# A change to a kernel

A Trainium2 kernel in raw Bass. Each change is traced through the code before it is run; then its result is given, and at the end why.

## The inputs

From the reference program:

~~~python
D_MODEL = 1024
BATCH = 1
SEQ = 256
DEPTH = 2
MEM_LEN = 256
POOL_WIDTH = D_MODEL // 2
POOL_GROUPS = 4
POOL_WINDOWS = (2, 4, 8, 16)
POOL_GROUP_IN = POOL_WIDTH // POOL_GROUPS
POOL_GROUP_OUT = D_MODEL // POOL_GROUPS
CONV_WIDTH = D_MODEL // 2
CONV_KERNEL = 31
IN_COLS = POOL_WIDTH + 2 * CONV_WIDTH + 2 * D_MODEL
N_XHEADS = 4
XHEAD_DIM = D_MODEL // N_XHEADS
D_FF = 2816
N_EXPERTS = 8
TOP_K = 2
N_DENSE = (DEPTH + 1) // 2
N_MOE = DEPTH // 2
EPS = 1e-6
kernel_name = "hybrid_pool_conformer_xattn_moe_trunk"
_drawn_inputs = setup_inputs
def setup_inputs(seed: int = 0) -> dict:
    key = jax.random.key(seed)
    ks = iter(jax.random.split(key, 32))
    f32 = jnp.float32
    def w(shape, fan_in):
        return jax.random.normal(next(ks), shape, f32) * (fan_in ** -0.5)
    def gain(shape):
        return 1.0 + 0.01 * jax.random.normal(next(ks), shape, f32)
    def bias(shape):
        return 0.01 * jax.random.normal(next(ks), shape, f32)
    return {
        "x": jax.random.normal(next(ks), (BATCH, SEQ, D_MODEL), f32),
        "mem": jax.random.normal(next(ks), (BATCH, MEM_LEN, D_MODEL), f32),
        "g_mix": gain((DEPTH, D_MODEL)),
        "w_in": w((DEPTH, D_MODEL, IN_COLS), D_MODEL),
        "w_pool": w((DEPTH, POOL_GROUPS, POOL_GROUP_IN, POOL_GROUP_OUT), POOL_GROUP_IN),
        "pool_scale": 1.0 + 0.02 * jax.random.normal(next(ks), (DEPTH, D_MODEL), f32),
        "w_dw": w((DEPTH, CONV_KERNEL, 1, CONV_WIDTH), CONV_KERNEL),
        "b_dw": bias((DEPTH, CONV_WIDTH)),
        "conv_ln_g": gain((DEPTH, CONV_WIDTH)),
        "conv_ln_b": bias((DEPTH, CONV_WIDTH)),
        "w_conv_out": w((DEPTH, CONV_WIDTH, D_MODEL), CONV_WIDTH),
        "w_mix_out": w((DEPTH, D_MODEL, D_MODEL), D_MODEL),
        "g_xattn": gain((DEPTH, D_MODEL)),
        "g_mem": gain((DEPTH, D_MODEL)),
        "w_xq": w((DEPTH, D_MODEL, D_MODEL), D_MODEL),
        "w_xkv": w((DEPTH, D_MODEL, 2 * D_MODEL), D_MODEL),
        "w_xo": w((DEPTH, D_MODEL, D_MODEL), D_MODEL),
        "g_ffn": gain((DEPTH, D_MODEL)),
        "w_ffn_gu": w((N_DENSE, D_MODEL, 2 * D_FF), D_MODEL),
        "w_ffn_down": w((N_DENSE, D_FF, D_MODEL), D_FF),
        "w_router": w((N_MOE, D_MODEL, N_EXPERTS), D_MODEL),
        "b_router": bias((N_MOE, N_EXPERTS)),
        "w_moe_gu": w((N_MOE, N_EXPERTS, D_MODEL, 2 * D_FF), D_MODEL),
        "w_moe_down": w((N_MOE, N_EXPERTS, D_FF, D_MODEL), D_FF),
        "g_final": gain((D_MODEL,)),
    }
def setup_inputs(seed=0):
    import zlib
    import numpy as np
    out = dict(_drawn_inputs(seed))
    spreads = {}
    factors = {'g_mix': 3.067,
     'conv_ln_g': 6.317,
     'conv_ln_b': 4.026,
     'g_xattn': 8.0,
     'g_mem': 8.0,
     'g_final': 185.002,
     'g_ffn': 8.0,
     'b_router': 64.0}
    for name, (base, spread) in spreads.items():
        noise = np.random.default_rng([zlib.crc32(name.encode()), seed]).standard_normal(out[name].shape)
        drawn = base * np.exp(spread * noise) if base else spread * noise
        out[name] = jnp.asarray(drawn.astype(out[name].dtype))
    for name, factor in factors.items():
        out[name] = (out[name] * factor).astype(out[name].dtype)
    return out
~~~

## The kernel

This version passes the check below. Parts that the changes do not touch are left out, as marked.

~~~python
import math
from contextlib import ExitStack
import concourse.bass as bass
from concourse import mybir
F32 = mybir.dt.float32
F32R = mybir.dt.float32r
I32 = mybir.dt.int32
ALU = mybir.AluOpType
ACT = mybir.ActivationFunctionType
X_AXIS = mybir.AxisListType.X
P = 128
EPS = 1e-6
UNIT = 2048
# ... lines 14 to 27 stand in the diff
        self.of = {}
        self.before = {}
# ... lines 30 to 34 left out
        self.before[label], self.last[bank] = self.last[bank], label
# ... lines 36 to 70 left out
def trunk(nc, x, mem, g_mix, w_in, w_pool, pool_scale, w_dw, b_dw, conv_ln_g, conv_ln_b, w_conv_out,
# ... lines 72 to 74 left out
    S = x.shape[1]
# ... lines 76 to 78 left out
    CC = CW // P
# ... lines 80 to 92 left out
    NA = len(units)
    index = {u: n for n, u in enumerate(units)}
    MW = [1024, 1024, 512, 256]
# ... lines 96 to 103 left out
    NM = len(moe)
# ... lines 105 to 132 left out
        elif kind in ("mix", "xo") and j % 2 == 0:
# ... lines 134 to 208 left out
    with ExitStack() as ctx:
# ... lines 210 to 215 left out
        def share(*users):
            made = []
            for tensors in users:
                with ExitStack() as scope:
                    made += [scope.enter_context(nc.sbuf_tensor(n, s, d)) for n, s, d in tensors]
            names, size = "_".join(t[0] for t in users[0]), max(
                sum(math.prod(s[1:]) for n, s, d in tensors) for tensors in users)
# ... lines 223 to 232 stand in the diff
            nonlocal at
            at += n
            assert at <= RING_M * UNIT
            return arena[:, at - n:at]
# ... lines 237 to 241 left out
        pTl = kTl
# ... lines 243 to 255 left out
        sgc = pu[:, :, PPAD:PPAD + S]
# ... lines 257 to 262 stand in the diff
            [("MH", [P, KC * S], F32R), ("ML", [P, KC * S], F32R)],
            [("hThm", [P, D], F32R), ("hTlm", [P, D], F32R), ("early0", [P, D], F32), ("early1", [P, D], F32)],
            [("xT", [P, KC, S], F32)])
        SH, SL, ysb, sgm, yh, yl, upper_r, ones_r = share(
# ... lines 267 to 270 left out
        hTh, hTl, fin_gain = share([("hTh", [P, 2, S], F32R), ("hTl", [P, 2, S], F32R)],
# ... lines 272 to 348 left out
        hi_ready, lo_ready, unit_used = sem("hi_ready"), sem("lo_ready"), sem("unit_used")
# ... lines 350 to 396 left out
        def upto(turn, each, first):
            return turn * each + first
# ... lines 399 to 434 left out
        for i in range(NM):
# ... lines 436 to 438 left out
        def through(n):
            label = last_result(*units[n])
            return full(label) if label else (unit_used, used_at[n])
        def mthrough(i, turn):
            off, label = i // NM, moe_result(i % NM)
            if label:
# ... lines 445 to 450 stand in the diff
        views = ((pu, 0), (s1, 0), (s2, 1), (s1, 0), (s2, 1))
# ... lines 452 to 550 left out
        def width(n):
            return 1024 if n < NA and units[n][0] == "wpool" else UNIT
        block = ctx.enter_context(nc.Block())
        @block.sync
        def _(sp):
            sp.dma_start(xs[:, 0, :], x[0].rearrange("(t p) d -> p t d", p=P)[:, 0]).then_inc(x_in[0], 16)
            sp.dma_start(rows[0:DEPTH * KC, 0, :], g_mix.rearrange("l (k p) -> (l k) p", p=P)).then_inc(gmix_in, 16)
            sp.dma_start(wdst("a", 0)[:, 0:4], wsrc(*units[0])[:, 0:4]).then_inc(first_half, 16)
            sp.dma_start(wdst("a", 0)[:, 4:8], wsrc(*units[0])[:, 4:8]).then_inc(raw_landed[0], 16)
            sp.dma_start(wdst("b", 1), wsrc(*units[1])).then_inc(raw_landed[1], 16)
            r = DEPTH * KC
            for src in (g_xattn, g_mem, g_ffn, pool_scale, b_dw, conv_ln_g, conv_ln_b):
                v = src.rearrange("l (k p) -> (l k) p", p=P)
                sp.dma_start(rows[r:r + v.shape[0], 0, :], v).then_inc(rows_in, 16)
# ... lines 565 to 567 left out
            sp.dma_start(brow[:, :], b_router).then_inc(rows_in, 16)
            for n, (kind, L, j) in list(enumerate(units))[2:]:
                if n == 3:
                    sp.dma_start(mem_in, mem[0].rearrange("(t p) d -> p t d", p=P)).then_inc(mem_in_s, 16)
                if n >= RING_A:
                    sp.wait_ge(lo_ready, n - RING_A + 1)
                dst, src = wdst(kind, n % RING_A), wsrc(kind, L, j)
                if kind == "gu":
                    for s in range(2):
                        sp.dma_start(dst[:, :, s, :], src[:, :, s, :]).then_inc(raw_landed[n % RING_A], 16)
                else:
                    sp.dma_start(dst, src).then_inc(raw_landed[n % RING_A], 16)
            def load_expert_unit(e, i):
                kind, b, q = moe[i]
                s = i % RING_M
                if kind == "down":
                    w = w_moe_down[0].rearrange("e (b k p) n -> e b p k n", k=2, p=P)
                    src = w[bass.ds(e, 1), F0[b] // 256 + q].rearrange("o p k n -> (o p) k n")
                    sp.dma_start(wdst("down", s), src).then_inc(raw_landed[s], 16)
# ... lines 587 to 589 left out
                if kind == "gu":
                    ks = KC * 128 // fw
                    dst = raw[s].rearrange("p (k s f) -> p k s f", s=2, f=fw)
                    for h in range(2):
                        src = w[bass.ds(e, 1), :, ks * q:ks * q + ks, h, f0:f0 + fw].rearrange("o p k f -> (o p) k f")
                        sp.dma_start(dst[:, :, h, :], src).then_inc(raw_landed[s], 16)
                else:
                    h = 0 if kind == "g" else 1
                    src = w[bass.ds(e, 1), :, 2 * q:2 * q + 2, h, f0:f0 + fw].rearrange("o p k f -> (o p) k f")
                    sp.dma_start(raw[s].rearrange("p (k f) -> p k f", k=2), src).then_inc(raw_landed[s], 16)
            last_dense = {i: max(n for n in range(NA) if n % RING_A == i) for i in range(RING_A)}
            for i in (0, 3, 1, 4, 5, 2, *range(6, RING_M)):
                if i < RING_A:
                    sp.wait_ge(lo_ready, last_dense[i] + 1)
                elif i == RING_A:
                    sp.wait_ge(s_lo, CC * DEPTH)
                    sp.wait_ge(o_lo, 4 * DEPTH)
                load_expert_unit(0, i)
            def load_rows(e, turn, count=P):
                sp.wait_ge(g_lo, upto(turn, 2, 4))
                sp.dma_start(xg[0:count], xblock[bass.ds(e, 1), 0:count].rearrange("o p d -> (o p) d")
                             ).then_inc(xg_in, 16)
            def store_y(e, turn, count=P):
                sp.wait_ge(y_out, upto(turn, 2, 2))
                sp.dma_start(xblock[bass.ds(e, 1), 0:count].rearrange("o p d -> (o p) d"), ysb[0:count, :]
                             ).then_inc(y_stored, 16)
# ... lines 616 to 622 stand in the diff
                    load_rows(1, 0, rows_of(1))
            sp.wait_ge(order_ready, 1)
# ... lines 625 to 631 stand in the diff
                    if i == 22:
                        load_rows(turn + 1, turn, rows_of(turn + 1))
            sp.wait_ge(nit_ready, 1)
            n = sp.value_load(n_it[0:1, 0:1], min_val=NE - 1, max_val=2 * NE - 1)
# ... lines 636 to 649 stand in the diff
            sp.dma_start(fin_gain[:, :, :], g_final.rearrange("(o k p) -> o k p", o=1, p=P).to_broadcast([P, KC, P])
                         ).then_inc(gfin_in, 16)
            for r in range(1, 4):
                m, t = divmod(r, 2)
                sp.wait_ge(out_ready, r)
                sp.dma_start(out[0].rearrange("(t p) d -> p t d", p=P)[:, t, m * 512:m * 512 + 512],
                             xn[:, t, m * 512:m * 512 + 512]).then_inc(stored, 16)
            sp.wait_ge(stored, 4 * 16)
        LANDS = {"gu": 32}
        landed = [0] * RING_M
        dense_landed = []
        for n, (kind, L, j) in enumerate(units):
            landed[n % RING_A] += LANDS.get(kind, 16)
            dense_landed.append(landed[n % RING_A])
# ... lines 664 to 669 left out
        def _(pool):
# ... lines 671 to 838 left out
            pool.wait_ge(y_stored, upto(turn, 16, 16))
            pool.wait_ge(g_lo, upto(turn, 2, 4))
# ... lines 841 to 848 left out
        def _(act):
            a = nc.scalar
            def hi(n):
                if n >= NA:
                    i = n - NA
# ... lines 854 to 863 stand in the diff
                    ms = slice(m * 512, m * 512 + 512)
# ... lines 865 to 868 left out
            def norm_hi(kind, L, pieces=range(4)):
                N = norm_id(kind, L)
                for b in pieces:
                    act.wait_ge(*full(("norm", N, b)))
                    ps = bk(("norm", N, b))[:, :].rearrange("p (c s) -> p c s", c=2)
                    for c in range(2):
                        ins = a.activation(XH[:, 2 * b + c, :], ps[:, c, :], ACT.Copy,
# ... lines 876 to 890 left out
            def v_copies(L, m):
                for t in range(NT):
                    act.wait_ge(*full(("v", L, m, t)))
                    a.activation(v_sb[:, t, m * 512:m * 512 + 512], bk(("v", L, m, t))[:, :],
                                 ACT.Copy).then_inc(v_ready, 1)
# ... lines 896 to 902 left out
            def prob_hi(L, h):
                act.wait_ge(*full(("pT", L, h)))
                a.activation(pTh[:, 2 * h:2 * h + 2, :], bk(("pT", L, h))[:, :].rearrange("p (c s) -> p c s", c=2),
                             ACT.Copy).then_inc(p_hi, 1)
            def out_hi(L, h):
                act.wait_ge(*full(("pv", L, h)))
                a.activation(XH[:, 2 * h:2 * h + 2, :], bk(("pv", L, h))[:, :].rearrange("p (c s) -> p c s", c=2),
                             ACT.Copy).then_inc(o_hi, 1)
            def k_copy(L, j):
                act.wait_ge(*full(("k", L, j)))
                a.activation(kT[:, 2 * j:2 * j + 2, :], bk(("k", L, j))[:, :].rearrange("p (c s) -> p c s", c=2),
                             ACT.Copy).then_inc(kT_ready, 1)
            def copy_hi(out, in_, full_label, s):
                act.wait_ge(*full(full_label))
                a.activation(out, in_, ACT.Copy).then_inc(s, 1)
# ... lines 918 to 924 left out
            a.activation(WH[:, 0, 0:1024], raw[0][:, 0:1024], ACT.Copy).then_inc(hi_half, 1)
# ... lines 926 to 933 left out
            for n, (kind, L, j) in enumerate(units):
# ... lines 935 to 1044 left out
                if kind == "q":
                    act.wait_ge(*full(("q", L, j)))
                    a.activation(qTh[:, 2 * j:2 * j + 2, :],
                                 bk(("q", L, j))[:, :].rearrange("p (c s) -> p c s", c=2),
                                 ACT.Copy).then_inc(q_hi, 1)
# ... lines 1050 to 1065 left out
                if (kind, L, j) == ("xo", 1, 3):
# ... lines 1067 to 1069 left out
                    for t in range(NT):
                        a.activation(xn[:, t, :], xn[:, t, :], ACT.Copy, scale=rs[:, N, t:t + 1]).then_inc(xn_ready, 1)
# ... lines 1072 to 1080 left out
                if (kind, j) == ("gu", 2):
                    act.wait_ge(*full(("hT", L, 0)))
                    a.activation(hTh[:, :, :], bk(("hT", L, 0))[:, :].rearrange("p (c s) -> p c s", c=2),
                                 ACT.Copy).then_inc(hT_hi, 1)
                if kind == "down" and j < NB - 2:
                    act.wait_ge(*full(("hT", L, j + 1)))
                    a.activation(hTh[:, :, :], bk(("hT", L, j + 1))[:, :].rearrange("p (c s) -> p c s", c=2),
                                 ACT.Copy).then_inc(hT_hi, 1)
                if kind == "down" and j == NB - 2:
                    act.wait_ge(*full(("hT", L, j + 1)))
                    for t in range(NT):
                        if t:
                            act.wait_ge(hT_lo, NB)
                            act.wait_ge(*through(n))
                        ts = slice(t * P, t * P + P)
                        a.activation(hTh[:, :, ts],
                                     bk(("hT", L, j + 1))[:, :].rearrange("p (c s) -> p c s", c=2)[:, :, ts],
                                     ACT.Copy).then_inc(hT_hi, 1)
# ... lines 1099 to 1101 left out
            def gather_hi(banks, at_full):
                for b in banks:
                    act.wait_ge(*at_full(b))
                    for c in range(2):
                        ins = a.activation(XH[:, 2 * b + c, 0:P], gathered(b)[:, c, :], ACT.Copy,
                                           scale=gcol("ffn", 1, 2 * b + c))
                    ins.then_inc(g_hi, 1)
            gather_hi(range(4), lambda b: full(("gather", b)))
            act.wait_ge(route, ROUTE_DIFF)
# ... lines 1111 to 1116 stand in the diff
                act.wait_ge(*mfull(("rowsT", b), turn))
                w = HALF if light else P
                a.activation(XH[:, 4 * b:4 * b + 4, 0:w], rows_T(b)[:, :, 0:w], ACT.Copy).then_inc(g_hi, 1)
            def light_scalar(turn, nth):
                def hi_m(i):
# ... lines 1122 to 1129 stand in the diff
                def copy_u(b, h):
                    act.wait_ge(*mfull(("u", b, h), turn))
                    a.activation(early1[:, h * 512:h * 512 + 512], mbk(("u", b, h))[:, :], ACT.Copy).then_inc(half_copied, 1)
                def silu(b, h):
                    act.wait_ge(*folded("g", b, h, nth))
                    act.wait_ge(h_ready, upto(turn, MP, 2 * NB + before_block[b]))
                    w = min(MW[b], 512) // 2
                    a.activation(sgm[:, h * 512:h * 512 + w], mbk(("g", b, h))[:, 0:w], ACT.Silu).then_inc(silu_done, 1)
                def hT_hi_m(b):
                    for h in range(max(1, MW[b] // 512)):
# ... lines 1140 to 1174 stand in the diff
                    a.activation(early1[0:HALF, m * 512:m * 512 + 512], bank[3 + m][HALF:P, :], ACT.Copy
                                 ).then_inc(y_low, 1)
            def turn_scalar(turn, last, next_light=False):
                def hi_m(i):
                    if last and i >= NM:
                        return
# ... lines 1181 to 1188 stand in the diff
                    w = min(MW[b], 512)
                    a.activation(sgm[:, h * 512:h * 512 + w], mbk(("g", b, h))[:, 0:w], ACT.Silu).then_inc(silu_done, 1)
                def hT_hi_m(b):
                    for h in range(max(1, MW[b] // 512)):
                        act.wait_ge(*mfull(("hT", b, h), turn))
                        w = min(MW[b], 512)
# ... lines 1195 to 1202 stand in the diff
                        silu(b, 0)
                        silu(b, 1)
                    if kind == "gu" and q == MW[b] // 128 - 1:
                        silu(b, 0)
                    if (kind, b, q) == ("down", MB - 2, 0):
                        hT_hi_m(MB - 1)
                        if last:
                            act.wait_ge(*mfull(("rowsT", 0), turn))
                            a.activation(PT, bank[ROWS_BANK[0]][:, 0:S].rearrange("p (t s) -> p t s", t=NT),
                                         ACT.Copy).then_inc(PT_ready, 1)
# ... lines 1213 to 1216 left out
                    if (kind, b) == ("down", MB - 1):
                        act.wait_ge(y_stored, upto(turn, 16, 16))
                        for m in range(2):
                            act.wait_ge(*mfull(("y", m), turn))
                            if last:
                                a.activation(yh[:, m, :], bank[3 + m][:, :], ACT.Copy).then_inc(y_hi, 1)
# ... lines 1223 to 1229 stand in the diff
                else:
# ... lines 1231 to 1233 left out
            with act.Fori(LOOP_FROM, n) as it:
                act.wait_ge(tab_ready, it - (LOOP_FROM - 1))
                a.activation(cnts[:, 3:4], cnts[:, 2:3], ACT.Silu).then_inc(tab_ready, 1)
                turn_scalar(it, False)
# ... lines 1238 to 1242 left out
            a.activation(xn[:, 0, ms], xs[:, 0, ms], ACT.Copy, scale=rs[:, norm_id("final", 0), 0:1]
# ... lines 1244 to 1247 left out
        def _(dve):
            v = nc.vector
            dve.wait_ge(c_cnt0, 1 + CC)
# ... lines 1251 to 1266 stand in the diff
                                       ALU.add).then_inc(var_ready, 1)
# ... lines 1268 to 1282 left out
            def mix_lo(L, b):
# ... lines 1284 to 1287 left out
                v.scalar_tensor_tensor(XL[:, 0, :], bk(("norm", N, 0))[:, 0:S], gcol("mix", L, 0),
                                       XH[:, 0, :].bitcast(F32), ALU.mult, ALU.subtract).then_inc(first_lo, 1)
                dve.wait_ge(ht_hi, 4 * N + 1)
                v.scalar_tensor_tensor(XL[:, 1, :], bk(("chunk1", L))[:, 0:S], gcol("mix", L, 1),
                                       XH[:, 1, :].bitcast(F32), ALU.mult, ALU.subtract).then_inc(ht_lo, 1)
# ... lines 1293 to 1315 left out
            def query_lo(L, j):
                dve.wait_ge(q_hi, 4 * L + j + 1)
                b = bk(("q", L, j))[:, :].rearrange("p (c s) -> p c s", c=2)
                v.tensor_tensor((SH, SL)[j // 2][:, 2 * (j % 2):2 * (j % 2) + 2, :], b,
                                qTh[:, 2 * j:2 * j + 2, :].bitcast(F32), ALU.subtract).then_inc(qT_ready, 1)
            def prob_lo(L, h):
                dve.wait_ge(p_hi, 4 * L + h + 1)
                b = bk(("pT", L, h))[:, :].rearrange("p (c s) -> p c s", c=2)
                v.tensor_tensor(pTl[:, 2 * h:2 * h + 2, :], b, pTh[:, 2 * h:2 * h + 2, :].bitcast(F32),
                                ALU.subtract).then_inc(pT_ready, 1)
# ... lines 1326 to 1630 left out
            def gather_lo(banks, want):
                for b in banks:
                    dve.wait_ge(g_hi, want(b))
                    for c in range(2):
                        kk = 2 * b + c
                        ins = v.scalar_tensor_tensor(XL[:, kk, 0:P], gathered(b)[:, c, :], gcol("ffn", 1, kk),
                                                     XH[:, kk, 0:P].bitcast(F32), ALU.mult, ALU.subtract)
                    ins.then_inc(g_lo, 1)
            gather_lo((0, 1), lambda b: b + 1)
            gather_lo((2,), lambda b: b + 1)
# ... lines 1641 to 1646 stand in the diff
            dve.wait_ge(gate_pair, 1)
            v.tensor_tensor(m12[:, 7, :], m12[:, 3, :], m12[:, 6, :], ALU.mult).then_inc(gate_pair, 1)
            def rows_lo(b, turn, light):
                dve.wait_ge(g_hi, upto(turn, 2, 4 + b + 1))
                if light:
                    v.tensor_tensor(XH[:, 4 * b:4 * b + 4, HALF:P], rows_T(b)[:, :, 0:HALF],
                                    XH[:, 4 * b:4 * b + 4, 0:HALF].bitcast(F32), ALU.subtract).then_inc(g_lo, 1)
                else:
                    v.tensor_tensor(XL[:, 4 * b:4 * b + 4, 0:P], rows_T(b),
                                    XH[:, 4 * b:4 * b + 4, 0:P].bitcast(F32),
                                    ALU.subtract).then_inc(g_lo, 1)
# ... lines 1658 to 1665 stand in the diff
                    up = mbk(("g", b, h))[:, w:2 * w] if b == MB - 1 else mbk(("u", b, h))[:, 0:w]
                    dve.wait_ge(silu_done, upto(turn, MP, 2 * NB + piece[b, h] + 1))
                    dve.wait_ge(*folded("u", b, h, nth))
                    v.tensor_tensor(hhm[:, hs], sgm[:, hs], up, ALU.mult).then_inc(h_ready, 1)
                def hT_lo_m(b):
                    for h in range(max(1, MW[b] // 512)):
                        dve.wait_ge(hT_hi, upto(turn, MP, NB + 1 + piece[b, h] + 1))
                        ch = chunk_halves(b, h)
# ... lines 1674 to 1697 stand in the diff
                    ms = slice(m * 512, m * 512 + 512)
                    v.tensor_tensor(ysb[0:HALF, ms], bank[3 + m][0:HALF, :], early1[0:HALF, ms], ALU.add
                                    ).then_inc(y_out, 1)
            def turn_vector(turn, last, next_light=False):
                def lo_m(i):
# ... lines 1703 to 1710 stand in the diff
                        dve.wait_ge(hT_hi, upto(turn, MP, NB + 1 + piece[b, h] + 1))
                        v.tensor_tensor(hTlm[:, hs], mbk(("hT", b, h))[:, 0:min(MW[b], 512)], hThm[:, hs].bitcast(F32),
                                        ALU.subtract).then_inc(hT_lo, 1)
                def gated(b, h, label, up):
                    hs = slice(h * 512, h * 512 + min(MW[b], 512))
                    dve.wait_ge(silu_done, upto(turn, MP, 2 * NB + piece[b, h] + 1))
                    dve.wait_ge(*mfull(label, turn))
                    v.tensor_tensor(hhm[:, hs], sgm[:, hs], up, ALU.mult).then_inc(h_ready, 1)
                def add_early(p):
# ... lines 1720 to 1724 left out
                    if j >= NT:
                        dve.wait_ge(early_add, p - 2 * NT + 1)
# ... lines 1727 to 1734 stand in the diff
                        for h in range(2):
# ... lines 1736 to 1756 left out
                    if last and (kind, b) == ("down", MB - 1):
                        for m in range(2):
# ... lines 1759 to 1765 stand in the diff
                else:
# ... lines 1767 to 1769 left out
            with dve.Fori(LOOP_FROM, n) as it:
                turn_vector(it, False)
# ... lines 1772 to 1794 left out
        def _(pe):
# ... lines 1796 to 1806 left out
            def split(n):
                pe.wait_ge(lo_ready, n + 1)
# ... lines 1809 to 1863 left out
            def feature_major(n, label, right_h, right_l, k_chunks, cols, ready=None):
                wh, wl = split(n)
                wh = wh.rearrange("p (k n) -> p k n", k=k_chunks)
                wl = wl.rearrange("p (k n) -> p k n", k=k_chunks)
# ... lines 1868 to 1880 left out
            def k_part(n, c, chunks):
                wh, wl = split(n)
                wh = wh.rearrange("p (k n) -> p k n", k=KC)
                wl = wl.rearrange("p (k n) -> p k n", k=KC)
# ... lines 1885 to 1891 left out
            def first_unit(n, L):
                wh = WH[:, n % HL, :].rearrange("p (k n) -> p k n", k=KC)
                wl = WL[:, n % HL, :].rearrange("p (k n) -> p k n", k=KC)
# ... lines 1895 to 1904 left out
            def conv_out(n, L, j):
                wh, wl = split(n)
                wh = wh.rearrange("p (k n) -> p k n", k=CC)
                wl = wl.rearrange("p (k n) -> p k n", k=CC)
# ... lines 1909 to 1921 left out
            def q_part(L, j, c, chunks):
                wh, wl = split(index["q", L, j])
                wh = wh.rearrange("p (k n) -> p k n", k=KC)
                wl = wl.rearrange("p (k n) -> p k n", k=KC)
# ... lines 1926 to 1976 left out
            def token_major(n, kind, L, j, left_h, left_l, ready=None, between=None, router=False):
                wh, wl = split(n)
                wh = wh.rearrange("p (k n) -> p k n", k=4)
                wl = wl.rearrange("p (k n) -> p k n", k=4)
# ... lines 1981 to 2035 left out
            for n, (kind, L, j) in enumerate(units):
# ... lines 2037 to 2046 left out
                elif kind == "wpool":
                    pe.wait_ge(pooled_lo, 2 * L + 2)
                    wh, wl = split(n)
# ... lines 2050 to 2118 left out
                elif kind == "gu":
                    b = j // 2
                    wh, wl = split(n)
                    wh = wh.rearrange("p (k n) -> p k n", k=4)
                    wl = wl.rearrange("p (k n) -> p k n", k=4)
# ... lines 2124 to 2139 left out
                elif kind == "down":
# ... lines 2141 to 2150 left out
                    wh, wl = split(n)
                    wh = wh.rearrange("p (k n) -> p k n", k=2)
                    wl = wl.rearrange("p (k n) -> p k n", k=2)
# ... lines 2154 to 2220 left out
            def rows_m(b, turn):
                pe.wait_ge(xg_in, upto(turn, 16, 16))
# ... lines 2223 to 2227 left out
            def light_tensor(turn, nth):
# ... lines 2229 to 2244 left out
                def hT_m(b):
                    for h in range(max(1, MW[b] // 512)):
                        pe.wait_ge(h_ready, upto(turn, MP, 2 * NB + piece[b, h] + 1))
# ... lines 2248 to 2254 left out
                for i, (kind, b, q) in enumerate(moe):
                    if i == 0:
                        pe.wait_ge(g_lo, upto(turn, 2, 3))
                    if i == 2:
                        pe.wait_ge(g_lo, upto(turn, 2, 4))
# ... lines 2260 to 2266 stand in the diff
                                claim_m((kind, b, 0), turn)
                            claim_m((kind, b, 1), turn)
                        for k in range(2):
                            kk = 2 * q + k
                            for h in range(2):
                                o = k * 1024 + h * 512
                                ins = both(mbk((kind, b, h))[:, :], XH[:, kk, 0:P], wh[:, o:o + 512], wl[:, o:o + 512],
# ... lines 2274 to 2278 left out
                    elif kind == "gu":
# ... lines 2280 to 2298 left out
                    else:
                        wh = wh.rearrange("p (k n) -> p k n", k=2)
                        wl = wl.rearrange("p (k n) -> p k n", k=2)
                        opens, final = (b, q) == (0, 0), b == MB - 1
                        for m in range(2):
                            ps = claim_m(("y", m), turn) if opens else bank[3 + m]
                            ms = slice(m * 512, m * 512 + 512)
                            for k in range(2):
                                ks = slice((2 * q + k) * P, (2 * q + k) * P + P)
                                ins = both(ps[:, :], hThm[:, ks], wh[:, k, ms], wl[:, k, ms], opens and k == 0,
# ... lines 2309 to 2315 left out
                    if i in FOLD_G:
# ... lines 2317 to 2323 stand in the diff
                        rows_m(1, turn)
            def turn_tensor(turn, last, first=False):
                def hT_m(b):
                    for h in range(max(1, MW[b] // 512)):
                        pe.wait_ge(h_ready, upto(turn, MP, 2 * NB + piece[b, h] + 1))
# ... lines 2329 to 2333 left out
                for i, (kind, b, q) in enumerate(moe):
# ... lines 2335 to 2339 left out
                    if not first and i == 0:
                        pe.wait_ge(g_lo, upto(turn, 2, 3))
                    if not first and i == 2:
                        pe.wait_ge(g_lo, upto(turn, 2, 4))
# ... lines 2344 to 2350 stand in the diff
                                claim_m((kind, b, 0), turn)
                            claim_m((kind, b, 1), turn)
                        for k in range(2):
                            kk = 2 * q + k
                            for h in range(2):
                                o = k * 1024 + h * 512
                                ins = mm3(mbk((kind, b, h))[:, :], XH[:, kk, 0:P], XL[:, kk, 0:P], wh[:, o:o + 512],
                                          wl[:, o:o + 512], kk == 0, kk == KC - 1)
# ... lines 2359 to 2362 left out
                    elif kind == "gu":
# ... lines 2364 to 2382 left out
                    else:
                        wh = wh.rearrange("p (k n) -> p k n", k=2)
                        wl = wl.rearrange("p (k n) -> p k n", k=2)
# ... lines 2386 to 2450 left out
~~~

## The check

Each version is built for the chip and then run in the instruction-level simulator with its race detector on. The run must end, and the outputs must be finite and agree with the reference within bounds. A version can fail by a data race, a semaphore race, a deadlock, NaN or inf, wrong values, a read of memory that it has not written, or a refusal by the build. The simulator fills memory that was never written with NaN and refuses most reads of bytes that still belong to an earlier tile.

## Change 1, to the kernel above

~~~diff
--- before.py
+++ after.py
@@ -14,14 +14,15 @@
 RING_A = 4
 RING_M = 11
 HL = 3
+AHEAD = 4
 WARM = 7
 EARLY_AT = (13, 14, 17, 18, 21, 22, 25, 26)
 WARM_UP = (11, 7)
 HALF = P // 2
 LIGHT = (1, 3, 5)
 LOOP_FROM = 6
-FOLD_G = {5: (0, 0), 6: (0, 1), 13: (1, 0), 14: (1, 1), 25: (2, 0), 30: (3, 0)}
-FOLD_U = {9: (0, 0), 10: (0, 1), 17: (1, 0), 18: (1, 1), 26: (2, 0)}
+FOLD_G = {4: (0, 0), 5: (0, 1), 12: (1, 0), 13: (1, 1), 24: (2, 0), 30: (3, 0)}
+FOLD_U = {8: (0, 0), 9: (0, 1), 16: (1, 0), 17: (1, 1), 25: (2, 0)}
 class BankPlan:
     def __init__(self):
         self.used = [0] * 8
@@ -223,10 +224,12 @@
             sb("home_" + names, [P, size])
             return made
         QKV = RING_A * UNIT
-        _, qTh, _, kTl, vl, arena = share(
+        _, qTh, _, kTl, vl, arena, arena_r = share(
             [("below", [P, QKV], F32), ("qTh", [P, 8, S], F32R), ("between", [P, 8, S], F32), ("kTl", [P, 8, S], F32R),
              ("vl", [P, NT, D], F32R)],
-            [("arena", [P, RING_M * UNIT], F32)])
+            [("arena", [P, RING_M * UNIT], F32)],
+            [("arena_r", [P, RING_M * UNIT], F32R)])
+        low = [arena_r[:, s * UNIT:(s + 1) * UNIT] for s in range(RING_M)]
         raw = [arena[:, s * UNIT:(s + 1) * UNIT] for s in range(RING_M)]
         at = RING_A * UNIT
         def carve(n):
@@ -257,6 +260,11 @@
         rows = gate_b[:, 0:3 * P].rearrange("p (r n) -> p r n", r=3)
         WH = sb("WH", [P, HL, UNIT], F32R)
         WL = sb("WL", [P, HL, UNIT], F32R)
+        high = [WH[:, 1, :], WH[:, 2, :], WL[:, 1, :], WL[:, 2, :], WH[:, 0, :], WL[:, 0, :]]
+        def hi_of(i):
+            return high[i % RING_M % 6]
+        def lo_of(i):
+            return low[i % RING_M]
         xs = sb("xs", [P, NT, D])
         xn = sb("xn", [P, NT, D])
         MH, ML, hThm, hTlm, early0, early1, xT = share(
@@ -445,6 +453,10 @@
                 b, k = per.of[label]
                 return bank_full[b], upto(turn, per.used[b], off * per.used[b] + base[b] + k)
             return unit_used, upto(turn, used_per, off * used_per + used_base + moe_used[i % NM])
+        def slot_free(i, turn):
+            if i < 6 and isinstance(turn, int) and turn == 0:
+                return through(NA - 3 + (0, 1, 0, 1, 2, 2)[i])
+            return mthrough(i - (5 if i % RING_M < 5 else RING_M if i % RING_M == 5 else 6), turn)
         xn_b = xn[:, :, :].rearrange("p t d -> p (t d)")
         s1 = xn_b[:, 0:W1].rearrange("p (c s) -> p c s", c=CC)
         s2 = xn_b[:, W1:W1 + W2].rearrange("p (c s) -> p c s", c=CC - 1)
@@ -616,7 +628,7 @@
             def rows_of(turn):
                 return HALF if turn in LIGHT else P
             for i in range(RING_M, NM):
-                sp.wait_ge(lo_ready, NA + i - RING_M + 1)
+                sp.wait_ge(*mthrough(i - RING_M, 0))
                 load_expert_unit(0, i)
                 if i == 22:
                     sp.wait_ge(xrows_out, 2 * NT * 16)
@@ -625,7 +637,7 @@
             for turn in range(1, LOOP_FROM):
                 e = sp.value_load(order[0:1, turn:turn + 1], min_val=1, max_val=NE - 2)
                 for i in range(NM):
-                    sp.wait_ge(lo_ready, upto(turn, NM, NA + i - RING_M + 1))
+                    sp.wait_ge(*mthrough(i - RING_M, turn))
                     load_expert_unit(e, i)
                     if i == 14:
                         store_y(turn - 1, turn, rows_of(turn - 1))
@@ -636,14 +648,14 @@
             with sp.Fori(LOOP_FROM, n) as it:
                 e = sp.value_load(order[0:1, bass.ds(it, 1)], min_val=0, max_val=NE - 1)
                 for i in range(NM):
-                    sp.wait_ge(lo_ready, upto(it, NM, NA + i - RING_M + 1))
+                    sp.wait_ge(*mthrough(i - RING_M, it))
                     load_expert_unit(e, i)
                     if i == 14:
                         store_y(it - 1, it)
                     if i == 22:
                         load_rows(it + 1, it)
             for i in range(NM):
-                sp.wait_ge(lo_ready, upto(n, NM, NA + i - RING_M + 1))
+                sp.wait_ge(*mthrough(i - RING_M, n))
                 load_expert_unit(NE - 1, i)
                 if i == 14:
                     store_y(n - 1, n)
@@ -854,10 +866,13 @@
                     act.wait_ge(raw_landed[i % RING_M], landed_base[i % RING_M] + moe_landed[i])
                 else:
                     act.wait_ge(raw_landed[n % RING_A], dense_landed[n])
-                if n >= HL:
+                if n >= NA:
+                    act.wait_ge(*slot_free(i, 0))
+                elif n >= HL:
                     act.wait_ge(*through(n - HL))
-                s = raw[n % RING_A] if n < NA else raw[(n - NA) % RING_M]
-                a.activation(WH[:, n % HL, 0:width(n)], s[:, 0:width(n)], ACT.Copy).then_inc(hi_ready, 1)
+                s = raw[n % RING_A] if n < NA else raw[i % RING_M]
+                d = WH[:, n % HL, :] if n < NA else hi_of(i)
+                a.activation(d[:, 0:width(n)], s[:, 0:width(n)], ACT.Copy).then_inc(hi_ready, 1)
             def squares(N, src, pieces, ready):
                 for i, (m, t) in enumerate(pieces):
                     act.wait_ge(*ready(i, t))
@@ -1111,6 +1126,7 @@
             a.activation(m12[:, 3, :], m12[:, 2, :], ACT.Exp).then_inc(ex_ready, 1)
             act.wait_ge(zero_ready, 1)
             a.activation(cnts[:, 3:4], cnts[:, 2:3], ACT.Silu).then_inc(tab_ready, 1)
+            hi(NA + 3)
             act.sem_inc(y_out, 2)
             act.sem_inc(y_stored, 16)
             def rows_hi(b, turn, light):
@@ -1122,8 +1138,8 @@
                     s = (i % NM) % RING_M
                     extra = per_slot[s] if i >= NM else 0
                     act.wait_ge(raw_landed[s], upto(turn, per_slot[s], landed_base[s] + extra + moe_landed[i % NM]))
-                    act.wait_ge(*mthrough(i - HL, turn))
-                    a.activation(WH[:, (NA + i) % HL, :], raw[s], ACT.Copy).then_inc(hi_ready, 1)
+                    act.wait_ge(*slot_free(i, turn))
+                    a.activation(hi_of(i), raw[s], ACT.Copy).then_inc(hi_ready, 1)
                 def copy_g(b, h):
                     act.wait_ge(*mfull(("g", b, h), turn))
                     a.activation(early0[:, h * 512:h * 512 + 512], mbk(("g", b, h))[:, :], ACT.Copy).then_inc(half_copied, 1)
@@ -1140,35 +1156,33 @@
                         act.wait_ge(*mfull(("hT", b, h), turn))
                         a.activation(chunk_halves(b, h)[:, :, :, 0:HALF], hT_halves(b, h), ACT.Copy).then_inc(hT_hi, 1)
                 for i in range(NM):
-                    if i:
-                        hi_m(i + 2)
-                    if i in (4, 12):
+                    hi_m(i + AHEAD)
+                    if i in (3, 11):
                         copy_g(i // 8, 0)
                         copy_g(i // 8, 1)
-                    if i in (6, 14):
+                    if i in (4, 12):
                         silu(i // 8, 0)
+                    if i in (5, 13):
+                        silu(i // 8, 1)
                     if i in (7, 15):
-                        silu(i // 8, 1)
-                    if i in (8, 16):
-                        copy_u(i // 8 - 1, 0)
-                        copy_u(i // 8 - 1, 1)
-                    if i in (13, 21):
+                        copy_u(i // 8, 0)
+                        copy_u(i // 8, 1)
+                    if i in (12, 20):
                         hT_hi_m(i // 8 - 1)
-                    if i == 24:
+                    if i == 23:
                         copy_g(2, 0)
                         copy_u(2, 0)
-                    if i == 26:
+                    if i == 24:
                         silu(2, 0)
+                    if i == 28:
+                        hT_hi_m(2)
                     if i == 29:
-                        hT_hi_m(2)
-                    if i == 30:
                         copy_g(3, 0)
                     if i == 31:
                         silu(3, 0)
                         rows_hi(0, turn, False)
                         hT_hi_m(3)
                         rows_hi(1, turn, False)
-                hi_m(NM + 2)
                 act.wait_ge(*folded("u", 2, 0, nth))
                 for m in range(2):
                     act.wait_ge(*mfull(("y", m), turn))
@@ -1181,8 +1195,8 @@
                     s = (i % NM) % RING_M
                     extra = per_slot[s] if i >= NM else 0
                     act.wait_ge(raw_landed[s], upto(turn, per_slot[s], landed_base[s] + extra + moe_landed[i % NM]))
-                    act.wait_ge(*mthrough(i - HL, turn))
-                    a.activation(WH[:, (NA + i) % HL, :], raw[s], ACT.Copy).then_inc(hi_ready, 1)
+                    act.wait_ge(*slot_free(i, turn))
+                    a.activation(hi_of(i), raw[s], ACT.Copy).then_inc(hi_ready, 1)
                 def silu(b, h):
                     act.wait_ge(*mfull(("g", b, h), turn))
                     act.wait_ge(h_ready, upto(turn, MP, 2 * NB + before_block[b]))
@@ -1195,8 +1209,7 @@
                         a.activation(hThm[:, h * 512:h * 512 + w], mbk(("hT", b, h))[:, 0:w],
                                      ACT.Copy).then_inc(hT_hi, 1)
                 for i, (kind, b, q) in enumerate(moe):
-                    if i:
-                        hi_m(i + 2)
+                    hi_m(i + AHEAD)
                     if kind in ("g", "gu") and q == 0 and b >= 1:
                         hT_hi_m(b - 1)
                     if kind == "g" and q == 3:
@@ -1223,7 +1236,6 @@
                             else:
                                 a.activation(ysb[:, m * 512:m * 512 + 512], bank[3 + m][:, :],
                                              ACT.Copy).then_inc(y_out, 1)
-                hi_m(NM + 2)
             for turn in range(LOOP_FROM):
                 if turn in LIGHT:
                     light_scalar(turn, LIGHT.index(turn))
@@ -1251,16 +1263,19 @@
             v.reciprocal(icnt[:, :, :], m16[:, :, :]).then_inc(c_cnt, 1)
             def lo(n):
                 dve.wait_ge(hi_ready, n + 1)
-                s = raw[n % RING_A] if n < NA else raw[(n - NA) % RING_M]
-                w = width(n)
+                if n >= NA:
+                    i = n - NA
+                    v.tensor_tensor(lo_of(i), raw[i % RING_M], hi_of(i).bitcast(F32), ALU.subtract
+                                    ).then_inc(lo_ready, 1)
+                    return
+                s, w = raw[n % RING_A], width(n)
                 v.tensor_tensor(WL[:, n % HL, 0:w], s[:, 0:w], WH[:, n % HL, 0:w].bitcast(F32),
                                 ALU.subtract).then_inc(lo_ready, 1)
             def lo_expert(i, half):
                 if half == 0:
                     dve.wait_ge(hi_ready, NA + i + 1)
                 hs = slice(half * 1024, half * 1024 + 1024)
-                return v.tensor_tensor(WL[:, (NA + i) % HL, hs], raw[i][:, hs],
-                                       WH[:, (NA + i) % HL, hs].bitcast(F32), ALU.subtract)
+                return v.tensor_tensor(lo_of(i)[:, hs], raw[i][:, hs], hi_of(i)[:, hs].bitcast(F32), ALU.subtract)
             def norm_var(N):
                 dve.wait_ge(sq_done, 4 * N + 4)
                 v.scalar_tensor_tensor(vv[:, N, :], ss[:, N, :, 0], EPS, ss[:, N, :, 1], ALU.add,
@@ -1641,6 +1656,7 @@
             lo_expert(1, 1).then_inc(lo_ready, 1)
             gather_lo((3,), lambda b: b + 1)
             lo(NA + 2)
+            lo(NA + 3)
             dve.wait_ge(ex_ready, 1)
             link(v.tensor_scalar(m12[:, 6, :], m12[:, 3, :], 1.0, None, ALU.add))
             v.reciprocal(m12[:, 6, :], m12[:, 6, :]).then_inc(gate_pair, 1)
@@ -1658,8 +1674,8 @@
             def light_vector(turn, nth):
                 def lo_m(i):
                     dve.wait_ge(hi_ready, upto(turn, NM, NA + i + 1))
-                    v.tensor_tensor(WL[:, (NA + i) % HL, :], raw[(i % NM) % RING_M],
-                                    WH[:, (NA + i) % HL, :].bitcast(F32), ALU.subtract).then_inc(lo_ready, 1)
+                    v.tensor_tensor(lo_of(i), raw[i % RING_M], hi_of(i).bitcast(F32), ALU.subtract
+                                    ).then_inc(lo_ready, 1)
                 def gated(b, h):
                     w = min(MW[b], 512) // 2
                     hs = slice(h * 512, h * 512 + w)
@@ -1674,24 +1690,21 @@
                         v.tensor_tensor(ch[:, :, :, HALF:P], hT_halves(b, h), ch[:, :, :, 0:HALF].bitcast(F32),
                                         ALU.subtract).then_inc(hT_lo, 1)
                 for i in range(NM):
-                    if i:
-                        lo_m(i + 2)
-                    if i in (10, 18):
+                    lo_m(i + AHEAD)
+                    if i in (9, 17):
                         gated(i // 8 - 1, 0)
                         gated(i // 8 - 1, 1)
-                    if i in (13, 21):
+                    if i in (12, 20):
                         hT_lo_m(i // 8 - 1)
-                    if i == 27:
+                    if i == 25:
                         gated(2, 0)
                     if i == 28:
                         hT_lo_m(2)
-                    if i == 30:
+                    if i == 31:
                         gated(3, 0)
                         rows_lo(0, turn, False)
                         hT_lo_m(3)
-                    if i == 31:
                         rows_lo(1, turn, False)
-                lo_m(NM + 2)
                 dve.wait_ge(y_stored, upto(turn, 16, 16))
                 for m in range(2):
                     dve.wait_ge(y_low, 2 * nth + m + 1)
@@ -1703,8 +1716,8 @@
                     if last and i >= NM:
                         return
                     dve.wait_ge(hi_ready, upto(turn, NM, NA + i + 1))
-                    v.tensor_tensor(WL[:, (NA + i) % HL, :], raw[(i % NM) % RING_M],
-                                    WH[:, (NA + i) % HL, :].bitcast(F32), ALU.subtract).then_inc(lo_ready, 1)
+                    v.tensor_tensor(lo_of(i), raw[i % RING_M], hi_of(i).bitcast(F32), ALU.subtract
+                                    ).then_inc(lo_ready, 1)
                 def hT_lo_m(b):
                     for h in range(max(1, MW[b] // 512)):
                         hs = slice(h * 512, h * 512 + min(MW[b], 512))
@@ -1727,8 +1740,7 @@
                     v.scalar_tensor_tensor(xs[:, t, ms], early[j][:, ms], early_gate[:, j:j + 1], xs[:, t, ms],
                                            ALU.mult, ALU.add).then_inc(early_add, 1)
                 for i, (kind, b, q) in enumerate(moe):
-                    if i:
-                        lo_m(i + 2)
+                    lo_m(i + AHEAD)
                     if kind in ("g", "gu") and q == 0 and b >= 1:
                         hT_lo_m(b - 1)
                     if kind == "u" and q == 3:
@@ -1759,7 +1771,6 @@
                             dve.wait_ge(y_hi, m + 1)
                             v.tensor_tensor(yl[:, m, :], bank[3 + m][:, :], yh[:, m, :].bitcast(F32),
                                             ALU.subtract).then_inc(y_lo, 1)
-                lo_m(NM + 2)
             for turn in range(LOOP_FROM):
                 if turn in LIGHT:
                     light_vector(turn, LIGHT.index(turn))
@@ -2260,7 +2271,7 @@
                     if kind == "down" and q % 2 == 0:
                         pe.wait_ge(hT_lo, upto(turn, MP, NB + 1 + piece[b, q // 2] + 1))
                     pe.wait_ge(lo_ready, upto(turn, NM, NA + i + 1))
-                    wh, wl = WH[:, (NA + i) % HL, :], WL[:, (NA + i) % HL, :]
+                    wh, wl = hi_of(i), lo_of(i)
                     if kind in ("g", "u"):
                         if q == 0:
                             if b == 0:
@@ -2317,7 +2328,7 @@
                         fold("g", *FOLD_G[i])
                     if i in FOLD_U:
                         fold("u", *FOLD_U[i])
-                    if i in (12, 20, 28):
+                    if i in (11, 19, 27):
                         hT_m(i // 8 - 1)
                     if i == 31:
                         hT_m(3)
@@ -2344,7 +2355,7 @@
                     if kind == "down" and q % 2 == 0:
                         pe.wait_ge(hT_lo, upto(turn, MP, NB + 1 + piece[b, q // 2] + 1))
                     pe.wait_ge(lo_ready, upto(turn, NM, NA + i + 1))
-                    wh, wl = WH[:, (NA + i) % HL, :], WL[:, (NA + i) % HL, :]
+                    wh, wl = hi_of(i), lo_of(i)
                     if kind in ("g", "u"):
                         if q == 0:
                             if b == 0:
~~~

### Trace

1. Hunks in order.
   - Constants: AHEAD = 4; the fold steps move one earlier.
   - `share`: gains `arena_r`, an F32R view of the arena bytes; `low[s]` sits on `raw[s]`.
   - `high`: six slots carved from WH and WL. `hi_of(i)` uses i % 11 % 6, `lo_of(i)` uses i % 11.
   - `slot_free`: the new wait before a high half is written.
   - sync: refill waits go from `lo_ready` to `mthrough(i - RING_M, ·)`.
   - ACT: `hi` takes a new destination and wait for n >= NA, `hi(NA + 3)` is added, `hi_m` runs at i + 4, and the light steps are renumbered.
   - DVE: `lo`, `lo_expert` and `lo_m` write in place; `lo(NA + 3)` is added; steps are renumbered.
   - PE: reads `hi_of`/`lo_of`; hT steps become 11, 19, 27.

2. Counts. An expert has 1024·5632 + 2816·1024 weights. A unit holds 128·2048 = 262144, so 22 + 11 units give NM = 33 = 3·11. Therefore (i % NM) % 11 equals i % 11, and the shortened `raw[i % RING_M]` names the same slot as before. The prologue handles 0..3 and a turn handles 4..36, which is 33 per turn, so `upto(turn, NM, NA + i + 1)` still matches `lo_ready`.

3. Does the in-place low half destroy anything early? `v.tensor_tensor(lo_of(i), raw[i % RING_M], hi_of(i).bitcast(F32), ALU.subtract` reads and writes the same elements of one slot, at equal offsets and in fp32. The Trainium skill's Vector page gives `tensor_tensor` no two-port mode, so the split-half overlap hazard does not arise. `hi_of(i)` was written under `hi_ready`. The raw slot now lives until PE has used unit i, and the sync refill waits `mthrough(i - RING_M, turn)`, the unit that held that slot. At turn 0 refills start at i = 11 and wait for unit 0; at turn 1, i = 0 waits for unit 22 of turn 0. This closes.

4. Steady reuse of high slots. i = 11 is slot 0, last held by unit 6 = 11 - 5. i = 16 has r = 5, slot 5, last held by 5 = 16 - 11. i = 17 has r = 6, slot 0, last held by 11 = 17 - 6. i = 36 has r = 3, slot 3, last held by 31. `slot_free` names the right unit in each case. In turn 0, i = 6..10 wait on units 0..4. Correct.

5. Could ACT stall in a circle? Step i asks for unit i - 1 or i - 2 (a much older one when r = 5) before its other work. Light: `copy_u(0, ·)` at step 7 needs unit 6 and u's result; PE folds it after units 8 and 9; `gated(0, ·)` follows at DVE step 9, whose `lo_m(13)` needs hi 13, hence unit 8 only. `hT_m(0)` at PE step 11 then has its input, and `hT_hi_m(0)` comes at ACT step 12. At the end, step 31's `hi_m(35)` has r = 2 and waits for unit 30, which precedes `hT_m(3)`; step 32's `hi_m(36)` waits for unit 31. No cycle shows in the printed lines.

6. The hand-over from dense units remains. For i < 6 at turn 0: `return through(NA - 3 + (0, 1, 0, 1, 2, 2)[i])`. The slots are WH1, WH2, WL1, WL2, WH0, WL0. The table is right only if unit NA - 3 occupies ring position 1, NA - 2 position 2 and NA - 1 position 0, that is NA % 3 = 1. Is it?

7. NA from shapes. Per layer: w_in 1024·3584 / 262144 = 14; wpool is 4·128·256, one unit of width 1024 (`return 1024 if n < NA and units[n][0] == "wpool" else UNIT`); conv_out 2; mix 4; q 4; k and v 8; xo 4. That is 37, and 74 for two layers. The dense FFN adds 22 gu (b = j // 2, eleven blocks) and 11 down, so NA = 107. The list of units is left out, but every weight must be covered once at these widths, and `wpool` waits on `2 * L + 2`, so there is one such unit per layer. The sync order (0, 3, 1, 4, 5, 2) agrees: with 107 units the arena slots 3, 0, 1, 2 were last held by 103, 104, 105, 106, and slot 2 is refilled last.

8. 107 % 3 = 2. Dense units keep `WH[:, n % HL, :]`: unit 104 is in position 2, 105 in 0, 106 in 1. The table therefore waits as follows.
   - i = 0 writes WH1, which holds unit 106's high half, after unit 104 only.
   - i = 1 writes WH2 (unit 104) after 105: safe.
   - i = 2 writes WL1, unit 106's low half, after unit 104 only.
   - i = 3 writes WL2 after 105: safe.
   - i = 4, 5 write WH0 and WL0 after 106: safe.

   Before the change `hi(NA)` wrote position 107 % 3 = 2 behind `through(NA - HL)`, unit 104, which was exact.

9. Does another line order `hi(NA)` after PE's use of unit 106? Its raw wait is for arena slot 0, refilled once `lo_ready` reaches last_dense[0] + 1 = 105, so it implies low half 104 only. ACT's own order puts hi(106) earlier, but DVE's `lo(106)` reads WH1 afterwards and PE's matmuls of unit 106 read WH1 and WL1 later. On ACT, the split hT block for the last chunk waits at most on `through(n)` of unit 105. The call placing `hi(NA)` is in lines left out. `gather_hi`, the first printed wait surely beyond unit 106, comes after the dense loop, while DVE needs `lo_expert(1, 1)` before `gather_lo((3,), ...)`, so the first expert copies are meant to overlap the dense tail.

10. Consequence: ACT may write WH1 while DVE or PE still needs unit 106 there. The engines are unsynchronised except through semaphores, as the Trainium skill's overview states, and no printed semaphore orders these accesses. `hi(NA + 2)` onto WL1 stands behind the same too early wait, perhaps masked by its later position. If the writes happened to fall late the values would survive, but the detector judges ordering.

11. Weighing. Ring arithmetic, refill waits, counts and light schedule hold. The hand-over table assumes NA % 3 = 1 while the shapes give 2, so the first expert high half lands on the last dense unit's weights behind too early a wait. The forecast is a data race at that hand-over; the remaining doubt is the unprinted position of `hi(NA)` and the unprinted unit list.

Verdict before the run: it fails with a data race (chance of passing: 27 in 100).

### Result

The version failed with a data race.

~~~text
RaceCondition: Single-core race (core 0)
WRITE(WH) without proper synchronization with prior op READ(WH) which is DVE instruction #618, but this WRITE is only synchronized with DVE instructions through #616.
Prior Instruction I-5910 : DVE TensorTensor wait:S[hi_ready]>=107 out=[dt.float32r@WL_set+2048:[[6144, 128], [1, 2048]]] in=[dt.float32@arena_set+4096:[[22528, 128], [1, 2048]], dt.float32@WH_set+2048:[[6144, 128], [1, 2048]]] op=AluOpType.subtract  update:S[lo_ready]++1
Current Instruction I-3187 : ACT Activation wait:S[bank_full1]>=27 out=[dt.float32r@WH_set+2048:[[6144, 128], [1, 2048]]] in=[dt.float32@arena_set:[[22528, 128], [1, 2048]], 0, 1, 0] func=ActivationFunctionType.Copy  update:S[hi_ready]++1
~~~

## Trying a fix

Step 8 found it. I-5910, waiting hi_ready>=107, is lo(106) reading WH_set+2048, position 1; I-3187 is hi(NA) writing there behind unit 104's bank_full1>=27. Reordering `high` to positions 2, 0, 2, 0, 1, 1 matches the existing waits, WL1's too, without delaying the copies.

~~~diff
--- before.py
+++ after.py
@@ -261,5 +261,5 @@
         WH = sb("WH", [P, HL, UNIT], F32R)
         WL = sb("WL", [P, HL, UNIT], F32R)
-        high = [WH[:, 1, :], WH[:, 2, :], WL[:, 1, :], WL[:, 2, :], WH[:, 0, :], WL[:, 0, :]]
+        high = [WH[:, 2, :], WH[:, 0, :], WL[:, 2, :], WL[:, 0, :], WH[:, 1, :], WL[:, 1, :]]
         def hi_of(i):
             return high[i % RING_M % 6]
~~~

Units 104, 105 and 106 occupy positions 2, 0 and 1, so waits on 104, 105, 104, 105, 106, 106 now free exactly the slots written. Later reuse depends only on slot indices and is unchanged; no wait, count or allocation changes. Delaying hi(NA) to unit 106 instead could have stalled the dense tail. The remaining risk is a second fault in the renumbered expert schedule or left-out lines that the early race hid. Chance of passing: 84 in 100.

The patched version passed the check.

The run confirms the reordered slots in the simulator; the patched version was not run on a chip. The patch cures the fault: each hand-over wait now covers its slot's last user, and no order is added. It keeps the whole change, but its fixed positions hold only for NA % 3 = 2. The WL1 part was not tested alone, and the stall feared from a later wait rests on left-out lines.

## Why change 1 failed

Rule, from the code and the message: a slot's release wait, or another wait that the writing engine has already passed, must cover the last unit that used it; the release wait does so by naming that unit or a later one. Before the change `n % HL` chose the slot and `through(n - HL)` the wait, so the two agreed for any NA. The change replaced both with fixed lists that must agree with NA. The Trainium skill's overview page says engines synchronise only by semaphores, so on a chip the overwrite could corrupt unit 106's low half and its matmul.

The trace in hindsight. The forecast was right, by the true cause; steps 6 to 8 decided it and hold. The message shows that `hi(NA)` does stand too early, and the patched version, which differs only in the order of the slots, bears out the count.

Step 9 is partly false: "waits at most on `through(n)` of unit 105". The dense FFN belongs to layer 0 (`N_DENSE` is 1, and the experts use `gcol("ffn", 1, ...)`), so in layer order its units likely lie in 37 to 69 and 105 belongs to layer 1. The finding does not depend on it. The overlap with the dense tail was inferred there from the printed place of `lo_expert(1, 1)`; the call of `hi(NA)` is left out, but the message bears the inference out. Step 1 is loose in one place: the fold of `(3, 0)` stays at step 30, and only the other ten folds move one earlier.

The second too early wait that step 10 names, WL1 at i = 2 behind unit 104, was not reported by the run; it is absent from the patched version, where i = 2 takes WL2.

To carry over. When slots of an old ring are re-mapped to a new one, compute each slot's last user from the real unit count modulo the ring depth and check that the release wait names that unit or a later one.
